# A change to a kernel

A Trainium2 kernel in raw Bass. Each change is traced through the code before it is run; then its result is given, and at the end why.

## The inputs

From the reference program:

~~~python
D_MODEL = 1024
BATCH = 1
SEQ = 1024
DEPTH = 2
DEC_BATCH = 8
DEC_SEQ = 1
PAST_LEN = 256
PAGE_SIZE = 128
N_A_LAYERS = DEPTH // 2
N_B_LAYERS = DEPTH - N_A_LAYERS
HG_HEADS = 8
HG_DK = D_MODEL // HG_HEADS
HG_DV = D_MODEL // HG_HEADS
CHUNK = 64
DA_HEADS = 4
DA_HEAD_DIM = D_MODEL // (2 * DA_HEADS)
Q_BLOCK = 128
N_BUCKETS = 32
MAX_DISTANCE = 128
D_FF = ((-(-8 * D_MODEL // 3)) + 255) // 256 * 256
EPS = 1e-6
kernel_name = 'yoco_hgrn2_diffattn_decode_step'
_drawn_inputs = setup_inputs
def setup_inputs(seed: int = 0) -> dict:
    key = jax.random.key(seed)
    ks = jax.random.split(key, 26)
    n_pages = PAST_LEN // PAGE_SIZE
    n_used = DEC_BATCH * n_pages
    n_pool = n_used + max(1, n_used // 4)
    f32 = jnp.float32
    def nrm(k, shape, scale):
        return jax.random.normal(k, shape, f32) * scale
    def gain(k, shape):
        return 1.0 + 0.02 * jax.random.normal(k, shape, f32)
    kv_shape = (n_pool, PAGE_SIZE, DA_HEADS, 2 * DA_HEAD_DIM)
    page_table = jax.random.permutation(ks[5], n_pool)[:n_used].reshape(DEC_BATCH, n_pages).astype(jnp.int32)
    return {
        'x_prompt': nrm(ks[0], (BATCH, SEQ, D_MODEL), 1.0),
        'x_sample': nrm(ks[1], (DEC_BATCH, DEC_SEQ, D_MODEL), 1.0),
        'cache_k': nrm(ks[2], kv_shape, 1.0),
        'cache_v': nrm(ks[3], kv_shape, 1.0),
        'state_hgrn': nrm(ks[4], (N_A_LAYERS, DEC_BATCH, HG_HEADS, HG_DK, HG_DV), 0.3),
        'page_table': page_table,
        'w_in_a': nrm(ks[6], (N_A_LAYERS, D_MODEL, 4 * D_MODEL), D_MODEL ** -0.5),
        'lower_bound': nrm(ks[7], (N_A_LAYERS + 1, D_MODEL), 0.1),
        'gnorm_a': gain(ks[8], (N_A_LAYERS, D_MODEL)),
        'w_out_a': nrm(ks[9], (N_A_LAYERS, D_MODEL, D_MODEL), D_MODEL ** -0.5),
        'w_q_b': nrm(ks[10], (N_B_LAYERS, D_MODEL, D_MODEL), D_MODEL ** -0.5),
        'lambda_q1': nrm(ks[11], (N_B_LAYERS, DA_HEAD_DIM), 0.1),
        'lambda_k1': nrm(ks[12], (N_B_LAYERS, DA_HEAD_DIM), 0.1),
        'lambda_q2': nrm(ks[13], (N_B_LAYERS, DA_HEAD_DIM), 0.1),
        'lambda_k2': nrm(ks[14], (N_B_LAYERS, DA_HEAD_DIM), 0.1),
        'subln_b': gain(ks[15], (N_B_LAYERS, 2 * DA_HEAD_DIM)),
        'w_out_b': nrm(ks[16], (N_B_LAYERS, D_MODEL, D_MODEL), D_MODEL ** -0.5),
        'kv_norm': gain(ks[17], (D_MODEL,)),
        'w_kv': nrm(ks[18], (D_MODEL, 2 * D_MODEL), D_MODEL ** -0.5),
        'rel_bias': nrm(ks[19], (N_BUCKETS, DA_HEADS), 0.5),
        'norm_mix': gain(ks[20], (DEPTH, D_MODEL)),
        'norm_ffn': gain(ks[21], (DEPTH, D_MODEL)),
        'w_gate_up': nrm(ks[22], (DEPTH, D_MODEL, 2 * D_FF), D_MODEL ** -0.5),
        'w_down': nrm(ks[23], (DEPTH, D_FF, D_MODEL), D_FF ** -0.5),
        'norm_final': gain(ks[24], (D_MODEL,)),
    }
def setup_inputs(seed=0):
    import zlib
    import numpy as np
    out = dict(_drawn_inputs(seed))
    spreads = {}
    factors = {'gnorm_a': 4.17,
     'lambda_q2': 64.0,
     'lambda_k2': 29.721,
     'subln_b': 28.805,
     'kv_norm': 2.875,
     'norm_ffn': 2.76,
     'norm_final': 7.886,
     'lambda_q1': 2.81}
    for name, (base, spread) in spreads.items():
        noise = np.random.default_rng([zlib.crc32(name.encode()), seed]).standard_normal(out[name].shape)
        drawn = base * np.exp(spread * noise) if base else spread * noise
        out[name] = __import__('jax').numpy.asarray(drawn.astype(out[name].dtype))
    for name, factor in factors.items():
        out[name] = (out[name] * factor).astype(out[name].dtype)
    return out
~~~

## The kernel

This version passes the check below. Parts that the changes do not touch are left out, as marked.

~~~python
import math
from contextlib import ExitStack
import numpy as np
import concourse.bass as bass
from concourse import mybir
F32 = mybir.dt.float32
F32R = mybir.dt.float32r
BF16 = mybir.dt.bfloat16
I32 = mybir.dt.int32
U16 = mybir.dt.uint16
ALU = mybir.AluOpType
ACT = mybir.ActivationFunctionType
AX = mybir.AxisListType.X
P = 128
D = 1024
C = D // P
SEQ = 1024
NB = SEQ // P
DEC = 8
T = SEQ + DEC
# ... lines 21 to 25 left out
AH = 4
PAST = 256
PAGE = 128
NPG = PAST // PAGE
# ... lines 30 to 36 left out
SLAB = 2048
# ... lines 38 to 51 left out
def build(nc, i, o):
    ctx = ExitStack()
    with ctx:
        base = (nc.sbuf_base + 63) // 64 * 64
        cursor = [base]
        def at(name, shape, dt, offset):
            return nc.alloc_sbuf_tensor_at(name, shape, dt, offset=offset)
        def place(name, shape, dt=F32):
            size = int(np.prod(shape[1:])) * (2 if dt == BF16 else 4)
            t = at(name, shape, dt, cursor[0])
# ... lines 62 to 64 left out
        X = place("resid", [P, C, T])
# ... lines 66 to 69 left out
        XH32 = at("act_hi_scratch", [P, C, T], F32, xh_at)
        XL32 = at("act_whole", [P, C, T], F32, xl_at)
        WST = place("w_stage", [P, SLAB])
# ... lines 73 to 77 left out
        ident = place("ident", [P, P])
# ... lines 79 to 92 left out
        frs = place("final_rstd", [P, NB + 1])
# ... lines 94 to 96 left out
        PT = place("page_ids", [1, DEC * NPG], I32)
        arena = (cursor[0] + 63) // 64 * 64
        assert arena + 65536 <= nc.sbuf_usable_end, (arena, nc.sbuf_usable_end)
# ... lines 100 to 102 left out
        q_rows = nc.dram_tensor("q_sample_rows", (DEC, D), F32, kind="Internal").ap()
        dist_rows = nc.dram_tensor("dist_rows", (AH, 384), F32, kind="Internal").ap()
        IO_BEFORE = (NB + 1, 0)
        def sem(name):
            return ctx.enter_context(nc.semaphore(name))
        w_hi = sem("w_hi")
        w_scaled = sem("w_scaled")
        w_split = sem("w_split")
# ... lines 111 to 117 stand in the diff
        whole_ready = sem("whole_ready")
        norm_sq = sem("norm_sq")
        hi_ready = sem("hi_ready")
        x_spilled = sem("x_spilled")
        norm_acc = sem("norm_acc")
# ... lines 123 to 178 left out
        d_halves = sem("d_halves")
        d_pe, d_act, d_dve = sem("d_pe"), sem("d_act"), sem("d_dve")
        D_PE = {"logit_full": 1, "bias_full": 2, "a_full": 3, "o_full": 4, "ss_full": 5}
        D_ACT = {"bias": 1, "exp": 2, "at": 3, "rows": 4, "sq": 5, "ss": 6, "rstd": 7, "hi": 9, "squares": 10}
# ... lines 183 to 221 left out
        d_products = sem("d_products")
# ... lines 223 to 225 left out
        dq_in = [sem(f"dq_in{s}") for s in range(2)]
        v_scaled = sem("v_scaled")
        v_summed = sem("v_summed")
        d_rel_in = sem("d_rel_in")
# ... lines 230 to 236 stand in the diff
        consts = sem("consts")
        vec_in = sem("vec_in")
        vec_full = sem("vec_full")
        lam_full = sem("lam_full")
        ys_full = sem("ys_full")
        vec_ready = sem("vec_ready")
# ... lines 243 to 248 left out
        OPENED = 1
# ... lines 250 to 259 left out
        S_Q = S_F0 + 3 * NPAIR
        S_KV, S_WOB, S_F1 = S_Q + 4, S_Q + 12, S_Q + 18
        NSLAB = S_F1 + 3 * NPAIR
        IN_ORDER = (0, 3, 1, 2)
        w = [arena]
        def part(name, shape, dt=F32):
            t = at(name, shape, dt, w[0])
            w[0] += int(np.prod(shape[1:])) * (2 if dt == BF16 else 4)
            assert w[0] <= arena + 65536
            return t
        xs = part("x_stage", [P, NB, D])
        xss = part("x_stage_sample", [DEC, D])
        w[0] = arena
        Q = [part(f"hg_q{s}", [P, T]) for s in range(2)]
        K = [part(f"hg_k{s}", [P, T]) for s in range(2)]
        G = [part(f"hg_gate{s}", [P, T]) for s in range(2)]
        F = part("hg_f", [P, T])
        V = part("hg_v", [P, T])
        O = part("hg_o", [P, T])
        assert w[0] >= arena + (NB + 1) * D * 4
# ... lines 280 to 288 left out
        SQ = at("squares", [P, SQN, T], F32, arena + 65536 - SQN * T * 4)
        w[0] = arena
# ... lines 291 to 293 left out
        w[0] = arena
        KTB, VTOK = [], []
# ... lines 296 to 298 left out
        VF = [part(f"v_feat{c}", [P, 384]) for c in range(2)]
# ... lines 300 to 302 left out
        BT = part("near_bias", [P, AH, 256])
        OSQ = part("o_square", [P, 256])
        QA = at("q_all", [P, C, T], F32, x_at)
        pb_at = arena + 16512 + 16384 + 3072 + 3072
        HK = at("hankel", [P, AH, 256], F32, pb_at)
# ... lines 308 to 314 stand in the diff
        QR = at("q_rows", [DEC, D], F32, pb_at + 12288)
        WHX = [at(f"w_hi_x{s}", [P, SLAB], F32R, arena + s * 16384) for s in range(2)]
        WLX = [at(f"w_lo_x{s}", [P, SLAB], F32R, arena + s * 16384 + 8192) for s in range(2)]
        w[0] = arena + 60544
        DOH = part("d_onehots", [NBUCKET + 1, PAST + 1])
        w[0] = arena + 61632
        DRB = part("d_rel", [NBUCKET + 1, AH])
        w[0] = arena + 61664
        DRX = part("d_rel_rows", [NBUCKET + 1, 2, AH, DEC])
        STS = part("d_scores_tok", [P, 2, 64])
        DPR = part("d_prod", [P, 64])
        DST = part("d_stats", [64, 8])
        w[0] = arena + 32896
        DB = part("d_bias", [64, PAST + 1])
        w[0] = arena + 32896 + 1056
        DLG = part("d_logits", [64, PAST + 1])
        w[0] = arena + 32896 + 2112
# ... lines 332 to 342 left out
        assert w[0] <= arena + 39936
        OR = at("o_rows", [DEC, D], F32, arena + 39936)
        RWS = [at(f"new_rows{s}", [DEC, D], F32, arena + 44032 + s * 4096) for s in range(2)]
        SQF = at("squares_b", [P, 3, SEQ], F32, arena + 52224)
        QR = at("q_rows", [DEC, D], F32, pb_at + 12288)
        YT = [at(f"y_rows{b}", [P, D], F32, arena + b * D * 4) for b in range(NB)]
        YS = at("y_rows_sample", [DEC, D], F32, arena + NB * D * 4)
# ... lines 350 to 359 left out
        def hi_before(ph):
            return C * SCALINGS.index(ph)
        def groups_before(ph):
            return 2 * C * NT // 2 * PROJECTIONS.index(ph)
        ROWS_A = [(), (), (0,), (2,), (), (), (), ()]
# ... lines 365 to 372 stand in the diff
        FILL_B = [(5,), (7,), (9,), (), (), (), (14,), ()]
        WOB_TILES = ([(s, 2 * s + m, t) for s in range(4) for m in range(2) for t in range(2)]
                     + [(s, (2 * s + m) % C, 2) for s in range(2, 6) for m in range(2)])
        def rows_a(h, n):
            return () if h == 0 else (LAST_ROWS_A if h == AH - 1 else ROWS_A)[n]
# ... lines 378 to 384 left out
        def _(sp):
            def slab(n, parts):
                sp.wait_ge(w_split, n + OPENED)
                for dst, src in parts:
                    sp.dma_start(dst, src).then_inc(w_staged, 16)
            st8 = WST[:].rearrange("p (k m n) -> p k m n", k=C, m=2)
            w_in = i["w_in_a"][0].rearrange("(k p) n -> p k n", p=P)
            wd_st = WST[:].rearrange("p (k n) -> p k n", k=2)
            def square(n0, count, wmat, start=0):
                src = wmat.rearrange("(k p) n -> p k n", p=P)
                st = WST[:].rearrange("p (k n) -> p k n", k=C)
                with sp.Fori(start, count) as j:
                    slab(j + n0, [(st[:, 4 * u:4 * u + 4, :], src[:, 4 * u:4 * u + 4, bass.ds(j * 256, 256)])
                                  for u in range(2)])
            def ffn(n0, l):
# ... lines 400 to 408 left out
                with sp.Fori(0, NPAIR - 1) as j:
# ... lines 410 to 414 left out
            for b in range(NB):
                sp.dma_start(xs[:, b, :], x_rows[b]).then_inc(chunk_in[b], 16)
            sp.dma_start(xss[:], i["x_sample"].rearrange("b a d -> (b a) d")).then_inc(xs_in, 16)
            with sp.Fori(0, HEADS) as h:
                for s in range(2):
                    slab(h * 2 + s, [(st8[:, :, u, :], w_in[:, :, bass.ds(h * P + IN_ORDER[2 * s + u] * D, P)])
                                     for u in range(2)])
            def out_early(n0, wmat, start, count):
                src = wmat.rearrange("(k p) n -> p k n", p=P)
                st = WST[:].rearrange("p (k n) -> p k n", k=C)
                with sp.Fori(start, count) as j:
# ... lines 426 to 435 left out
            w_out_b = i["w_out_b"][0].rearrange("(k p) n -> p k n", p=P)
            st = WST[:].rearrange("p (k n) -> p k n", k=C)
            def columns(n, src, c0):
                slab(n, [(st[:, 4 * u:4 * u + 4, :], src[:, 4 * u:4 * u + 4, c0:c0 + 256]) for u in range(2)])
# ... lines 440 to 446 stand in the diff
                pid = sp.value_load(PT[0:1, 2 * b + g:2 * b + g + 1], min_val=0, max_val=i["cache_k"].shape[0] - 1)
                sp.dma_start(dst[:], cache[bass.ds(pid, 1)].squeeze(0)).then_inc(signal, 16)
            def query(b):
                sp.dma_start(QBC[b % 2][:], bass.AP(q_rows.tensor, b * D, [[0, P], [1, D]])).then_inc(dq_in[b % 2], 16)
            def v_pages(b):
                for g in range(NPG):
                    page(vc, VPG[b % 4][g], v_page_in[b % 4], b, g)
            sp.wait_ge(pt_in, 16)
            sp.wait_ge(dq_stored, 16)
# ... lines 456 to 473 stand in the diff
            v_pages(0)
            v_pages(1)
            sp.wait_ge(pg_scored, DEC + OPENED)
            sp.wait_ge(d_halves, DEC)
            v_pages(2)
            v_pages(3)
            columns(S_WOB + 3, w_out_b, 768)
            for b in range(4, DEC):
                sp.wait_ge(pv_full, b - 3)
                v_pages(b)
            columns(S_WOB + 4, w_out_b, 0)
            columns(S_WOB + 5, w_out_b, 256)
            ffn(S_F1, 1)
            y_rows = o["y_prompt"].rearrange("a (b p) d -> (a b) p d", p=P)
            for b in range(NB):
                sp.wait_ge(io_copied[0], IO_BEFORE[0] + b + 1)
                sp.wait_ge(io_copied[1], IO_BEFORE[1] + b + 1)
                sp.dma_start(y_rows[b], YT[b][:]).then_inc(y_out[b % 2], 16)
            sp.wait_ge(io_copied[0], IO_BEFORE[0] + NB + 1)
            sp.dma_start(o["y_sample"].rearrange("b a d -> (b a) d"), YS[:]).then_inc(y_out[0], 16)
            sp.wait_ge(y_out[0], 16 * (NB // 2 + 1))
            sp.wait_ge(y_out[1], 16 * NB // 2)
        @block.gpsimd
        def _(pool):
            pool.sem_inc(w_split, 1)
# ... lines 499 to 504 left out
            step(g.memset(ident[:], 0.0))
            step(g.affine_select(out=ident[:], in_=ident[:], compare_op=ALU.not_equal, fill=1.0, base=0,
# ... lines 507 to 524 left out
            def split(n, cols=SLAB, gain=None):
                s = n % 2
                hi, lo = (WHX[n - S_WOB - 4], WLX[n - S_WOB - 4]) if S_WOB + 4 <= n < S_F1 else (WH[s], WL[s])
# ... lines 528 to 534 left out
                if gain is not None:
                    w3 = WST[:].rearrange("p (k n) -> p k n", k=C)
# ... lines 537 to 544 left out
                for part in parts:
                    last = g.tensor_tensor(hi[:, part], WST[:, part], ones[:, 0:1].to_broadcast([P, quarter]), ALU.mult)
                last.then_inc(w_hi, 1)
                pool.wait_ge(w_hi, n + 1)
                for part in parts:
                    last = g.tensor_tensor(lo[:, part], WST[:, part], hi[:, part], ALU.subtract)
                last.then_inc(w_split, 1)
# ... lines 552 to 573 left out
        def _(pe):
# ... lines 575 to 616 left out
            def ffn(ph, n0):
                F = 0 if ph == "f0" else 2 * NPAIR
                def gate_up(c, slot, n, downs, first=False):
                    pe.wait_ge(w_split, n + 1 + OPENED)
# ... lines 621 to 636 left out
                def down(p, par, slot, n, before):
                    pe.wait_ge(w_split, n + 1 + OPENED)
# ... lines 639 to 667 left out
            for b in range(NB):
# ... lines 669 to 671 left out
                for c in range(C):
                    last = pe.transpose(PS[:, 2 * (b % 3) + c // 4, c % 4 * P:(c % 4 + 1) * P], xs[:, b, c * P:(c + 1) * P], ident[:])
                last.then_inc(io_full[0], 1)
            pe.wait_ge(vec_in, 16 * 11)
            pe.transpose(PS[:, 7, 0:78], RS[0:78, 0:P], ident[0:78, 0:78]).then_inc(vec_full, 1)
            pe.wait_ge(xs_in, 16)
            pe.wait_ge(io_copied[0], 6)
            for c in range(C):
                last = pe.transpose(PS[:, 4, c * DEC:(c + 1) * DEC], xss[:, c * P:(c + 1) * P], ident[0:DEC, 0:DEC])
            last.then_inc(io_full[0], 1)
# ... lines 682 to 691 stand in the diff
                pe.wait_ge(w_split, n_slab + 1 + OPENED)
                pe.wait_ge(hg_free, idx + 1)
                group(s, m, t, t).then_inc(hg_full, 1)
                if m == 0 and t == 0:
                    retire(hg_full, idx)
# ... lines 697 to 705 left out
            def hg_turn_v(h):
# ... lines 707 to 709 left out
                for b in range(NB):
                    last = pe.transpose(PS[:, 5 + b // 4, (b % 4) * P:(b % 4 + 1) * P], V[:, b * P:(b + 1) * P], ident[:])
# ... lines 712 to 734 left out
            def hg_spread_v(h):
                pe.wait_ge(hg_vt_ready, h * 2 + 2)
                for b in range(DEC):
                    last = pe.matmul(PS[:, 5 + b // 4, (b % 4) * P:(b % 4 + 1) * P],
                                     V[:, SEQ + b:SEQ + b + 1].to_broadcast([P, P]), ident[:], start=True, stop=True)
                last.then_inc(hg_vb_full, 1)
            def hg_turn_k(h):
                pe.wait_ge(hg_spread_done, (h + 1) * NL)
                pe.wait_ge(hg_s1_ready, (h + 1) * DEC)
                for c in range(NB):
                    last = pe.transpose(PS[:, 5 + c // 4, (c % 4) * P:(c % 4 + 1) * P], K[h % 2][:, c * P:(c + 1) * P], ident[:])
# ... lines 746 to 759 left out
            def hg_output(h):
                pe.wait_ge(hg_s_ready, (h + 1) * (NL + 1))
                for c in range(NB):
                    dst, cs = PS[:, 3 + c // 4, (c % 4) * P:(c % 4 + 1) * P], slice(c * P, (c + 1) * P)
                    last = pe.matmul(dst, VT[:, c, :], SA[:, cs], start=True, stop=(c == 0))
                    if c:
                        pe.wait_ge(hg_state_ready, h * NB + c)
                        last = pe.matmul(dst, ST[:, c - 1, :], Q[h % 2][:, cs], start=False, stop=True)
                    if c % 4 == 3:
                        last.then_inc(hg_o_full, 1)
            def out_early(ph, n0, first, count, full, free, before):
                for g in range(first, first + count):
# ... lines 772 to 775 left out
                    pe.wait_ge(w_split, n + 1 + OPENED)
# ... lines 777 to 787 left out
            def out_late(ph, n, full, free):
# ... lines 789 to 791 left out
                pe.wait_ge(w_split, n + 1 + OPENED)
# ... lines 793 to 852 left out
            pe.wait_ge(w_split, 1 + OPENED)
# ... lines 854 to 860 left out
            pe.wait_ge(w_split, S_Q + 1 + OPENED)
# ... lines 862 to 866 left out
            for j in range(1, 4):
                pe.wait_ge(w_split, S_Q + j + 1 + OPENED)
# ... lines 869 to 873 left out
            def kv_group(g):
# ... lines 875 to 879 left out
                pe.wait_ge(w_split, n + 1 + OPENED)
# ... lines 881 to 988 left out
            def d_logits():
                pe.wait_ge(pg_scored, DEC + OPENED)
                pe.wait_ge(d_halves, DEC)
# ... lines 992 to 1004 left out
            def d_new_rows(s):
                pe.wait_ge(d_act, D_ACT["at"])
# ... lines 1007 to 1026 left out
            def wob_group(w):
# ... lines 1028 to 1032 left out
                pe.wait_ge(w_split, n + 1 + OPENED)
# ... lines 1034 to 1078 left out
            for b in range(NB + 1):
                dst, span = PS[0:P if b < NB else DEC, 3, b:b + 1], slice(b * P, min(T, (b + 1) * P))
# ... lines 1081 to 1091 left out
        def _(act):
# ... lines 1093 to 1101 left out
            act.dma_start(PT[:], bass.AP(i["page_table"].tensor, 0, [[DEC * NPG, 1], [1, DEC * NPG]])).then_inc(pt_in, 16)
# ... lines 1103 to 1105 left out
            for b in range(NB):
                act.wait_ge(chunk_in[b], 16)
                a.activation(XH32[:, b, 0:SEQ], xs[:, b, :], ACT.Square, accum_out=frs[:, b:b + 1]).then_inc(x_squared, 1)
            act.wait_ge(xs_in, 16)
            a.activation(XL32[0:DEC, 0, 0:SEQ], xss[:], ACT.Square, accum_out=frs[0:DEC, NB:NB + 1]).then_inc(x_squared, 1)
            act.wait_ge(x_squared, NB + 1)
            a.activation(frs[:, 0:NB], frs[:, 0:NB], ACT.Ln, bias=epst[:], scale=1.0 / D)
            a.activation(frs[0:DEC, NB:NB + 1], frs[0:DEC, NB:NB + 1], ACT.Ln, bias=epst[0:DEC, :], scale=1.0 / D).then_inc(x_squared, 1)
            act.wait_ge(x_squared, NB + 2)
            a.activation(frs[:, 0:NB], frs[:, 0:NB], ACT.Exp, scale=-0.5)
            a.activation(frs[0:DEC, NB:NB + 1], frs[0:DEC, NB:NB + 1], ACT.Exp, scale=-0.5).then_inc(x_squared, 1)
            act.wait_ge(vec_ready, 2)
# ... lines 1118 to 1121 left out
            def late_norm(ph):
                a.activation(lnt[:], epst[:], ACT.Ln)
                act.wait_ge(late_ss_full, 2 * LATE.index(ph) + 1)
                a.activation(RS[:, 0:SEQ], PS[:, 6:8, :].rearrange("p u n -> p (u n)"), ACT.Ln, bias=epst[:],
                             scale=1.0 / D).then_inc(late_ln, 1)
                act.wait_ge(late_ss_full, 2 * LATE.index(ph) + 2)
                a.activation(RS[:, SEQ:T], PS[:, 6, 0:DEC], ACT.Ln, bias=epst[:], scale=1.0 / D).then_inc(late_ln, 1)
# ... lines 1129 to 1134 left out
            def finish_projection(ph, norm_ph, gain):
                for m in range(C):
# ... lines 1137 to 1139 left out
                    a.activation(XH[:, m, :], X[:, m, :], ACT.Copy, scale=vec(gain)[:, m:m + 1]).then_inc(hi_ready, 1)
                    square(norm_ph, m)
            def finish_last():
                for m in range(C):
                    act.wait_ge(ffn_down_free, m * 3 + (2 * NPAIR * 12 + 24 * (NPAIR - 1) + 5))
                    square("fin", m)
                    a.activation(XL32[:, m, :], X[:, m, :], ACT.Copy, scale=vec(G_FIN)[:, m:m + 1]).then_inc(fin_ready, 1)
# ... lines 1147 to 1152 left out
            def split_hi(ph):
                for c in range(C):
                    act.wait_ge(whole_ready, whole_before(ph) + c + 1)
                    a.copy(XH[:, c, :], XL32[:, c, :]).then_inc(hi_ready, 1)
# ... lines 1157 to 1161 left out
            def hg_evacuate(h, q):
# ... lines 1163 to 1175 left out
                dst, func = ((Q[h % 2], ACT.Silu), (G[h % 2], ACT.Silu), (F, ACT.Sigmoid), (V, ACT.Copy))[r]
                act.wait_ge(hg_full, h * 12 + q + 1)
                a.activation(dst[:, tile(t)], PS[:, t, 0:TS], func).then_inc(hg_free, 1)
# ... lines 1179 to 1197 left out
            def hg_head(h, more):
                if not more:
                    act.wait_ge(hg_o_out, 16 * EARLY)
                    for c in range(EARLY):
                        act.dma_start(XL32[:, c, :], o_spill[:, c * T:(c + 1) * T]).then_inc(chunk_in[c], 16)
# ... lines 1203 to 1219 left out
                if not more:
# ... lines 1221 to 1224 left out
                    act.dma_start(XL32[:, EARLY, :], o_spill[:, EARLY * T:(EARLY + 1) * T]).then_inc(chunk_in[EARLY], 16)
# ... lines 1226 to 1264 left out
            def ffn(ph):
                F = 0 if ph == "f0" else 2 * NPAIR
# ... lines 1267 to 1301 left out
            def kv_copy(g):
                h, r = g // 12, g % 12
                t, u = r // 4, r % 4
                count, m = 3 if t < 2 else 2, 2 * h + u % 2
                blocks = slice(3 * t, 3 * t + count)
                turned = PS[:, 2, 0:count * P].rearrange("p (b n) -> p b n", b=count)
                if u < 2:
# ... lines 1309 to 1312 left out
                    a.copy(TKS[kk % 2][:, 0:count, :], turned).then_inc(kv_rows, 1)
                    act.wait_ge(kv_rows, g + 1)
                    act.dma_start(k_rows[:, blocks, m * P:(m + 1) * P], TKS[kk % 2][:, 0:count, :]).then_inc(k_out[kk % 2], 16)
                else:
                    dst = VTOK[h % 2][:, blocks, (u - 2) * P:(u - 1) * P]
# ... lines 1318 to 1320 left out
                    a.copy(dst, turned).then_inc(kv_rows, 1)
                    act.wait_ge(kv_rows, g + 1)
                    act.dma_start(v_rows[:, blocks, m * P:(m + 1) * P], dst).then_inc(v_out[h % 2], 16)
            def at_exps(i):
                n = i % NB
                act.wait_ge(at_max, i + 1)
                for e in range(2):
                    last = a.activation(PB[:, i % 2 + e, 0:(n + 1) * P], PB[:, i % 2 + e, 0:(n + 1) * P], ACT.Exp,
                                        bias=stat[:, i % 2, e:e + 1], accum_out=stat[:, i % 2, 2 + e:3 + e])
# ... lines 1330 to 1338 left out
            def at_square(i):
# ... lines 1340 to 1342 left out
                a.activation(OSQ[:].rearrange("p (c n) -> p c n", c=2), QA[:, 2 * h:2 * h + 2, n * P:(n + 1) * P], ACT.Square,
                             scale=1.0 / 16, accum_out=ms[:, n:n + 1]).then_inc(at_ms, 1)
# ... lines 1345 to 1349 left out
            def at_gain(i, bank=2, turned=0, at=0):
                h, n = i // NB, i % NB
                act.wait_ge(at_ot_turned, max(i + 1, turned) + OPENED)
                for c in range(2):
                    last = a.activation(QA[:, 2 * h + c, n * P:(n + 1) * P], PS[:, bank, at + c * P:at + (c + 1) * P],
                                        ACT.Copy, scale=lam[:, 4 + c:5 + c])
# ... lines 1356 to 1360 left out
                act.wait_ge(operand_split, hi_before("wob") + c + 1)
                if c >= 6:
                    act.wait_ge(late_split, c - 5)
                act.dma_start(X[:, c, :], x_spill[:, c * T:(c + 1) * T]).then_inc(chunk_in[c], 16)
            def d_half(b):
# ... lines 1366 to 1372 stand in the diff
            kv_copy(1)
            kv_copy(2)
            at_exps(0)
            act.wait_ge(dq_stored, 16)
            for item in range(AH * NB):
# ... lines 1378 to 1393 left out
                if h == AH - 1 and n in SCORES_MID:
                    d_half(SCORES_MID[n])
# ... lines 1396 to 1405 left out
                if h == AH - 1 and n in SCORES_END:
                    d_half(SCORES_END[n])
# ... lines 1408 to 1420 left out
            for n in range(EARLY_ROWS, NB):
                at_gain(LAST + n, bank=7, turned=AH * NB, at=256 * (n - EARLY_ROWS))
# ... lines 1423 to 1426 left out
            a.activation(DLG[:], DLG[:], ACT.Exp, bias=DST[:, 0:1], accum_out=DST[:, 1:2]).then_inc(d_act, 1)
# ... lines 1428 to 1430 left out
            a.copy(DAT[:], PS[:, 5, 0:P].rearrange("p (g n) -> p g n", g=NPG))
# ... lines 1432 to 1451 left out
            for j in range(C):
# ... lines 1453 to 1455 left out
                dst = SQF[:, (j - 1) % 3, :] if j else PS[:, 6:8, :].rearrange("p u n -> p (u n)")
                a.activation(dst, X[:, (j + 4) % C, 0:SEQ], ACT.Square).then_inc(norm_sq, 1)
            a.activation(SQS[:], X[:, :, SEQ:T], ACT.Square).then_inc(d_act, 1)
            for m in range(C):
                a.activation(XH[:, m, :], X[:, m, :], ACT.Copy, scale=vec(G_FFN1)[:, m:m + 1]).then_inc(hi_ready, 1)
# ... lines 1461 to 1465 left out
            a.activation(frs[:, 0:NB], PS[:, 3, 0:NB], ACT.Ln, bias=epst[:], scale=1.0 / D)
            a.activation(frs[0:DEC, NB:NB + 1], PS[0:DEC, 3, NB:NB + 1], ACT.Ln, bias=epst[0:DEC, :], scale=1.0 / D).then_inc(fin_ln, 1)
            act.wait_ge(fin_ln, 1)
            a.activation(frs[:, 0:NB], frs[:, 0:NB], ACT.Exp, scale=-0.5)
            a.activation(frs[0:DEC, NB:NB + 1], frs[0:DEC, NB:NB + 1], ACT.Exp, scale=-0.5).then_inc(fin_rs, 1)
            act.wait_ge(fin_rs, 1)
            for b in range(NB):
                act.wait_ge(io_full[0], IO_BEFORE[0] + b + 1)
                a.activation(YT[b][:, 0:512], PS[:, 4 + b % 2, :], ACT.Copy, scale=frs[:, b:b + 1]).then_inc(io_copied[0], 1)
            act.wait_ge(ys_full, 1)
            a.activation(YS[:], PS[0:DEC, 0:2, :].rearrange("p u n -> p (u n)"), ACT.Copy, scale=frs[0:DEC, NB:NB + 1]).then_inc(io_copied[0], 1)
        @block.vector
        def _(dve):
            v = nc.vector
            for signal in (at_logits, at_ot, pg_scored):
# ... lines 1481 to 1486 left out
            for b in range(NB):
                dve.wait_ge(io_full[0], b + 1)
                pair = 2 * (b % 3)
                v.tensor_copy(X[:, :, b * P:(b + 1) * P],
                              PS[:, pair:pair + 2, :].rearrange("p u (c n) -> p (u c) n", n=P)).then_inc(io_copied[0], 1)
# ... lines 1492 to 1494 left out
            v.tensor_tensor(lam[:, 7:8], CT[:, 76:77], CT[:, 77:78], ALU.mult).then_inc(vec_ready, 1)
            step(v.tensor_scalar(lam[:, 4:6], CT[:, SUBLN:SUBLN + 2], 1.0 - LAM_INIT, None, ALU.mult))
            step(v.tensor_tensor(tmp8[:, 8:16], vec(LB0), vec(LB1), ALU.max))
            v.tensor_tensor(tmp8[:, 0:8], vec(LB0), tmp8[:, 8:16], ALU.subtract)
            v.tensor_tensor(tmp8[:, 16:24], vec(LB1), tmp8[:, 8:16], ALU.subtract).then_inc(vec_ready, 1)
            dve.wait_ge(io_full[0], NB + 1)
# ... lines 1501 to 1508 stand in the diff
            step(v.tensor_tensor(XL32[:, :, SEQ:T], XL32[:, :, SEQ:T], PS[:, 4, 0:DEC].unsqueeze(1).to_broadcast([P, C, DEC]),
                                 ALU.mult))
            factor = PS[:, 6:8, :].rearrange("p u n -> p (u n)")
            def mix_rest(c):
                dve.wait_ge(hi_ready, c + 1)
                v.tensor_tensor(XL[:, c, :], XL32[:, c, :], XH[:, c, :], ALU.subtract).then_inc(operand_split, 1)
            for c in range(C):
                v.scalar_tensor_tensor(out=XL32[:, c, 0:SEQ], in0=factor, scalar=vec(G_MIX0)[:, c:c + 1], in1=X[:, c, 0:SEQ],
# ... lines 1517 to 1521 left out
            step(v.tensor_tensor(tmp8[:, 8:16], tmp8[:, 0:8], tmp8[:, 16:24], ALU.add))
            step(v.reciprocal(tmp8[:, 8:16], tmp8[:, 8:16]))
            step(v.tensor_tensor(lbv[:], tmp8[:, 0:8], tmp8[:, 8:16], ALU.mult))
            v.tensor_scalar(oml[:], lbv[:], -1.0, 1.0, ALU.mult, ALU.add).then_inc(lb_ready, 1)
            dve.wait_ge(vec_exp, 2)
            step(v.tensor_tensor(lam[:, 2:3], lam[:, 0:1], lam[:, 1:2], ALU.subtract))
            step(v.tensor_scalar(lam[:, 3:4], lam[:, 2:3], -1.0, -LAM_INIT, ALU.mult, ALU.add))
            dve.wait_ge(consts, 2)
            def sum_square(ph, c):
# ... lines 1531 to 1533 left out
                v.tensor_tensor(RS[:], SQ[:, 0, :] if c == 1 else RS[:], SQ[:, c % SQN, :], ALU.add).then_inc(norm_acc, 1)
# ... lines 1535 to 1537 left out
            def out_add(first, count, full, free):
                for g in range(first, first + count):
                    m, t = g // 3, g % 3
                    dve.wait_ge(full, g + 1)
                    v.tensor_tensor(X[:, m, tile(t)], X[:, m, tile(t)], PS[:, t, 0:TS], ALU.add).then_inc(free, 1)
# ... lines 1543 to 1546 left out
            def finish_projection(ph, norm_ph, gain):
                base = groups_before(ph)
                for m in range(C):
                    for t in range(NT):
                        q = NT * m + t
                        dve.wait_ge(proj_full, base + q + 1 + OPENED)
                        v.tensor_tensor(X[:, m, tile(t)], X[:, m, tile(t)], PS[:, q % 6, 0:TS], ALU.add).then_inc(proj_free, 1)
# ... lines 1554 to 1567 left out
            def hg_totals(h, l):
                fine = TOT[l] if l else F
                n = SEQ >> (l + 1)
                pair = fine[:, 0:2 * n].rearrange("p (n u) -> p n u", u=2)
# ... lines 1572 to 1574 left out
                v.tensor_tensor(TOT[l + 1][:], pair[:, :, 0], pair[:, :, 1], ALU.mult).then_inc(hg_tot, 1)
# ... lines 1576 to 1592 left out
            def hg_sample(h, b):
                dve.wait_ge(hg_vb_full, h + 1)
                dve.wait_ge(hg_s0f, h + 1)
                v.scalar_tensor_tensor(out=S0[:, b, :], in0=PS[:, 5 + b // 4, (b % 4) * P:(b % 4 + 1) * P],
                                       scalar=K[h % 2][:, SEQ + b:SEQ + b + 1], in1=S0[:, b, :], op0=ALU.mult,
                                       op1=ALU.add).then_inc(hg_s1_ready, 1)
            def hg_state(h, c):
# ... lines 1600 to 1605 left out
                else:
                    dve.wait_ge(hg_tot, (h + 1) * NL)
                    dve.wait_ge(hg_state_ready, h * NB + c)
                    v.scalar_tensor_tensor(out=ST[:, c, :], in0=ST[:, c - 1, :], scalar=TOT[NL][:, c:c + 1], in1=kv,
                                           op0=ALU.mult, op1=ALU.add).then_inc(hg_state_ready, 1)
# ... lines 1611 to 1654 left out
            def ffn(ph):
                F = 0 if ph == "f0" else 2 * NPAIR
# ... lines 1657 to 1671 left out
                def add_pair(p, norm_ph=None, rest=None):
                    dve.wait_ge(ffn_down_free, p * 24 + (F * 12 + 2))
                    for m in range(C):
                        for t in range(NT):
                            q = 3 * m + t
                            dve.wait_ge(ffn_down_full, p * 24 + (F * 12 + q + 1) + OPENED)
                            v.tensor_tensor(X[:, m, tile(t)], X[:, m, tile(t)], PS[:, 6 + q % 2, 0:TS],
                                            ALU.add).then_inc(ffn_down_free, 1)
# ... lines 1680 to 1723 left out
            def kv_take(g):
# ... lines 1725 to 1727 left out
                count = min(SEQ, cols.stop) - cols.start
                dve.wait_ge(kv_full, g + 1)
                if u < 2:
                    dst = KTB[h % 2][:, u, cols.start:cols.start + count]
                else:
                    dst = VF[u - 2][:, 0:count]
                    if g >= 4:
                        dve.wait_ge(kv_turned, g - 3)
                if t == 2:
                    v.tensor_tensor((KS, VSF)[u // 2][:, m, :], PS[:, g % 2, count:count + DEC], RS[:, SEQ:T], ALU.mult)
                v.tensor_tensor(dst, PS[:, g % 2, 0:count], RS[:, cols.start:cols.start + count], ALU.mult).then_inc(kv_free, 1)
            both = PS[:, 3:7, :].rearrange("p (c b) n -> p c (b n)", c=2)
            def at_logit(i):
# ... lines 1741 to 1746 left out
                if near:
                    v.tensor_scalar(pb[:, :, 0:near], both[:, :, 0:near], SCALE, c31[:, h:h + 1], ALU.mult, ALU.add)
                for e in range(2):
                    last = v.scalar_tensor_tensor(out=pb[:, e, near:width], in0=both[:, e, near:width], scalar=SCALE,
                                                  in1=BT[:, h, 256 - (width - near):256], op0=ALU.mult, op1=ALU.add)
                last.then_inc(at_logits, 1)
                dve.wait_ge(at_logits, i + 1 + OPENED)
                v.tensor_reduce(stat[:, i % 2, 0:2], pb[:, :, 0:width], AX, ALU.max, negate=True).then_inc(at_max, 1)
            def at_weights(i):
# ... lines 1756 to 1765 left out
                v.scalar_tensor_tensor(out=p0, in0=p1, scalar=st[:, 5:6], in1=p0, op0=ALU.mult, op1=ALU.add).then_inc(at_a, 1)
# ... lines 1767 to 1771 left out
            def at_variance(h, cols=slice(0, NB)):
                dve.wait_ge(at_ms, (h - 1) * NB + cols.stop)
                v.tensor_tensor(rfac[:, cols], ms[:, cols], s0e[:, h - 1, cols], ALU.add).then_inc(at_var, 1)
# ... lines 1775 to 1783 left out
            def d_prepare():
# ... lines 1785 to 1790 left out
                step(v.tensor_copy(DST[32:64, 3:4], lam[32:64, 3:4]))
                dve.wait_ge(q_sample, 1)
                dve.wait_ge(kv_free, 12 * AH)
                for c in range(2):
                    last = v.tensor_tensor(DPR[:].rearrange("p (c h b) -> p c h b", c=2, h=AH)[:, c],
# ... lines 1796 to 1809 stand in the diff
            at_weights(0)
            for item in range(AH * NB):
                h, n = item // NB, item % NB
                if item + 1 < AH * NB:
                    at_logit(item + 1)
# ... lines 1815 to 1820 left out
                if h == AH - 1 and n in SCORES_MID:
                    page_scores(SCORES_MID[n])
# ... lines 1823 to 1833 left out
                if h == AH - 1 and n in SCORES_END:
                    page_scores(SCORES_END[n])
# ... lines 1836 to 1843 left out
            def page_values(b):
# ... lines 1845 to 1851 left out
                for h in range(AH):
                    part = slice(256 * h, 256 * (h + 1))
                    last = v.scalar_tensor_tensor(out=slot[0][:, part], in0=slot[1][:, part],
                                                  scalar=DAS[:, 1, h * DEC + b:h * DEC + b + 1], in1=slot[0][:, part],
                                                  op0=ALU.mult, op1=ALU.add)
                last.then_inc(v_summed, 1)
            def wob_add(w):
# ... lines 1859 to 1862 left out
                v.tensor_tensor(X[:, m, cols], X[:, m, cols], PS[:, w % 3, 0:cols.stop - cols.start], ALU.add).then_inc(wob_free, 1)
# ... lines 1864 to 1867 left out
            step(v.scalar_tensor_tensor(out=DLG[:], in0=PS[0:64, 3, 0:PAST + 1], scalar=SCALE, in1=DB[:],
                                        op0=ALU.mult, op1=ALU.add))
            v.tensor_reduce(DST[:, 0:1], DLG[:], AX, ALU.max, negate=True).then_inc(d_dve, 1)
# ... lines 1871 to 1874 left out
            v.tensor_scalar(DDG[:], ident[0:64, 0:64], DLG[:, PAST:PAST + 1], None, ALU.mult).then_inc(d_dve, 1)
# ... lines 1876 to 1881 left out
            dve.wait_ge(d_act, D_ACT["at"])
            v.tensor_tensor(DAS[:], DAT[:, :, 0:32], DAT[:, :, 32:64], ALU.add)
            v.tensor_tensor(DANS[:], DAN[:, 0:32], DAN[:, 32:64], ALU.add).then_inc(d_dve, 1)
# ... lines 1885 to 1895 left out
            v.tensor_tensor(DO[:].rearrange("p c b -> p (c b)"), DT1[:].rearrange("p c b -> p (c b)"), PS[:, 7, 0:64],
                            ALU.add).then_inc(d_dve, 1)
            wob_add(12)
            dve.wait_ge(d_act, D_ACT["ss"])
            v.tensor_tensor(DRS[:], rows(DSQ[:], 0), rows(DSQ[:], 1), ALU.add).then_inc(d_dve, 1)
# ... lines 1901 to 1911 left out
            def sum_prompt(c):
                dve.wait_ge(norm_sq, nth("ffn1") * C + c + 1)
                dve.wait_ge(norm_acc, nth("ffn1") * (C - 1) + c - 1)
                v.tensor_tensor(total if c + 1 < C else RS[:, 0:SEQ], total, SQF[:, (c - 1) % 3, :], ALU.add).then_inc(norm_acc, 1)
# ... lines 1916 to 1927 left out
            for b in range(NB):
                dve.wait_ge(io_full[1], IO_BEFORE[1] + b + 1)
                v.tensor_scalar(YT[b][:, 512:1024], PS[:, 6 + b % 2, :], frs[:, b:b + 1], None, ALU.mult).then_inc(io_copied[1], 1)
# ... lines 1931 to 1953 left out
~~~

## The check

Each version is built for the chip and then run in the instruction-level simulator with its race detector on. The run must end, and the outputs must be finite and agree with the reference within bounds. A version can fail by a data race, a semaphore race, a deadlock, NaN or inf, wrong values, a read of memory that it has not written, or a refusal by the build. The simulator fills memory that was never written with NaN and refuses most reads of bytes that still belong to an earlier tile.

## Change 1, to the kernel above

~~~diff
--- before.py
+++ after.py
@@ -111,7 +111,6 @@
         w_staged = sem("w_staged")
         w_used = sem("w_used")
         x_squared = sem("x_squared")
-        x_diag = sem("x_diag")
         lb_ready = sem("lb_ready")
         norm_ss_full = sem("norm_ss_full")
         operand_split = sem("operand_split")
@@ -230,7 +229,7 @@
         pt_in = sem("pt_in")
         pv_full = sem("pv_full")
         pg_scored = sem("pg_scored")
-        k_page_in = sem("k_page_in")
+        k_page_in = [sem(f"k_page_in{s}") for s in range(2)]
         v_page_in = [sem(f"v_page_in{s}") for s in range(4)]
         xs_in = sem("xs_in")
         const_step = sem("const_step")
@@ -308,7 +307,8 @@
         OH = at("onehots", [NBUCKET + 1, 384 + PAST + 1], F32, pb_at + 4096)
         RBX = at("rel_rows", [NBUCKET + 1, AH], F32, pb_at + 8192)
         DR = at("dist_vals", [AH, 384], F32, pb_at + 8256)
-        KPG = [at(f"k_page{g}", [P, D], F32, arena + g * 4096) for g in range(NPG)]
+        KPG = [[at(f"k_page{g}", [P, D], F32, arena + g * 4096) for g in range(NPG)], [WST[:, g * D:(g + 1) * D] for g in range(NPG)]]
+        KPAIR = (0, 1, 0, 1, 0, 1, 0, 0)
         QBC = [at(f"d_q_all{s}", [P, D], F32, arena + 8192 + s * 4096) for s in range(2)]
         VPG = [[at(f"v_page{s}{g}", [P, D], F32, arena + 4096 * (2 * (s % 2) + g) + (16448 if s < 2 else 0)) for g in range(NPG)]
                for s in range(4)]
@@ -365,8 +365,8 @@
         ROWS_B = [(), (), (1,), (3,), (4,), (5,), (6,), (7,)]
         LAST_ROWS_A = [(), (), (0,), (2,), (4,), (6,), (), ()]
         LAST_ROWS_B = [(), (), (1,), (3,), (5,), (7,), (), ()]
-        SCORES_MID = {1: 0, 3: 3, 5: 6}
-        SCORES_END = {1: 1, 2: 2, 3: 4, 4: 5, 5: 7}
+        SCORES_MID = {1: 0, 2: 2, 3: 4, 4: 6, 5: 7}
+        SCORES_END = {1: 1, 2: 3, 3: 5}
         LAST = (AH - 1) * NB
         EARLY_ROWS = 6
         FILL_A = [(4,), (6,), (8,), (10,), (11,), (12,), (13,), (15,)]
@@ -440,7 +440,6 @@
             for h in range(AH):
                 columns(S_KV + 2 * h, w_kv, 256 * h)
                 columns(S_KV + 2 * h + 1, w_kv, D + 256 * h)
-            columns(S_WOB, w_out_b, 0)
             kc = i["cache_k"].rearrange("n t h d -> n t (h d)")
             vc = i["cache_v"].rearrange("n t h d -> n t (h d)")
             def page(cache, dst, signal, b, g):
@@ -456,18 +455,28 @@
             sp.wait_ge(at_av_full, 3 * NB + OPENED)
             sp.wait_ge(v_out[0], 16 * 12)
             sp.wait_ge(kv_turned, 36)
+            def k_pages(b):
+                pair = KPAIR[b]
+                users = [u for u in range(b) if KPAIR[u] == pair]
+                if users:
+                    sp.wait_ge(pg_scored, users[-1] + 1 + OPENED)
+                page(kc, KPG[pair][0], k_page_in[pair], b, 0)
+                if users:
+                    sp.wait_ge(d_halves, users[-1] + 1)
+                page(kc, KPG[pair][1], k_page_in[pair], b, 1)
             query(0)
-            for b in range(DEC):
-                if b:
+            k_pages(0)
+            query(1)
+            sp.wait_ge(w_split, S_WOB + OPENED)
+            for b in range(1, DEC):
+                k_pages(b)
+                if b + 1 < DEC and b:
                     sp.wait_ge(pg_scored, b + OPENED)
-                page(kc, KPG[0], k_page_in, b, 0)
-                if b:
-                    sp.wait_ge(d_halves, b)
-                page(kc, KPG[1], k_page_in, b, 1)
-                if b + 1 < DEC:
                     query(b + 1)
-                if b == 5:
-                    columns(S_WOB + 1, w_out_b, 256)
+                if b == 6:
+                    sp.wait_ge(d_halves, 6)
+                    columns(S_WOB, w_out_b, 0)
+            columns(S_WOB + 1, w_out_b, 256)
             columns(S_WOB + 2, w_out_b, 512)
             sp.wait_ge(at_av_full, AH * NB + OPENED)
             sp.wait_ge(v_out[1], 16 * 12)
@@ -682,10 +691,10 @@
             pe.wait_ge(vec_ready, 1)
             pe.matmul(PS[:, 5, 0:2], ones[:], lam[:, 6:8], start=True, stop=True).then_inc(lam_full, 1)
             for b in range(NB):
-                pe.wait_ge(x_diag, b + 1)
+                pe.wait_ge(vec_ready, 2 + b + 1)
                 pe.matmul(PS[:, 6 + b // 4, b % 4 * P:(b % 4 + 1) * P], ones[:], XL32[:, C - 1, b * P:(b + 1) * P],
                           start=True, stop=True)
-            pe.wait_ge(x_diag, NB + 1)
+            pe.wait_ge(vec_ready, 2 + NB + 1)
             pe.matmul(PS[:, 4, 0:DEC], ones[0:DEC, :], XL32[0:DEC, C - 1, SEQ:T], start=True, stop=True).then_inc(norm_ss_full, 1)
             pe.wait_ge(consts, 2)
             def hg_group(n_slab, s, m, t, idx):
@@ -1366,7 +1375,8 @@
                 act.wait_ge(d_products, b + 1)
                 for m in range(C):
                     r = m % 2 * 32 + m // 2 * DEC + b
-                    last = a.activation(KPG[1][:, m * P:(m + 1) * P], KPG[1][:, m * P:(m + 1) * P], ACT.Copy, accum_out=STS[:, 1, r:r + 1])
+                    part = KPG[KPAIR[b]][1][:, m * P:(m + 1) * P]
+                    last = a.activation(part, part, ACT.Copy, accum_out=STS[:, 1, r:r + 1])
                 last.then_inc(d_halves, 1)
             kv_copy(0)
             q_rows_out()
@@ -1501,8 +1511,8 @@
             v.tensor_copy(X[:, :, SEQ:T], PS[:, 4, 0:64].rearrange("p (c n) -> p c n", c=C)).then_inc(io_copied[0], 1)
             dve.wait_ge(x_squared, NB + 3)
             for b in range(NB):
-                v.tensor_scalar(XL32[:, C - 1, b * P:(b + 1) * P], ident[:], frs[:, b:b + 1], None, ALU.mult).then_inc(x_diag, 1)
-            v.tensor_scalar(XL32[0:DEC, C - 1, SEQ:T], ident[0:DEC, 0:DEC], frs[0:DEC, NB:NB + 1], None, ALU.mult).then_inc(x_diag, 1)
+                v.tensor_scalar(XL32[:, C - 1, b * P:(b + 1) * P], ident[:], frs[:, b:b + 1], None, ALU.mult).then_inc(vec_ready, 1)
+            v.tensor_scalar(XL32[0:DEC, C - 1, SEQ:T], ident[0:DEC, 0:DEC], frs[0:DEC, NB:NB + 1], None, ALU.mult).then_inc(vec_ready, 1)
             dve.wait_ge(io_copied[0], NB + 1)
             dve.wait_ge(norm_ss_full, 1)
             step(v.tensor_tensor(XL32[:, :, SEQ:T], X[:, :, SEQ:T], vec(G_MIX0).unsqueeze(2).to_broadcast([P, C, DEC]), ALU.mult))
@@ -1796,14 +1806,15 @@
                                            rows(QS[:], c), rows(KS[:], c), ALU.mult)
                 last.then_inc(d_dve, 1)
             def page_scores(b):
-                dve.wait_ge(k_page_in, 32 * (b + 1))
+                pages, pair = KPG[KPAIR[b]], KPAIR[b]
+                dve.wait_ge(k_page_in[pair], 32 * (KPAIR[:b].count(pair) + 1))
                 dve.wait_ge(dq_in[b % 2], 16 * (b // 2 + 1))
                 for g in (1, 0):
-                    last = v.tensor_tensor(KPG[g][:], KPG[g][:], QBC[b % 2][:], ALU.mult)
+                    last = v.tensor_tensor(pages[g][:], pages[g][:], QBC[b % 2][:], ALU.mult)
                     last.then_inc(d_products if g else d_product, 1)
                 dve.wait_ge(d_product, b + 1)
                 dst = STS[:, 0, :].rearrange("p (c h b) -> p h c b", c=2, h=AH)[:, :, :, b]
-                v.tensor_reduce(dst, KPG[0][:].rearrange("p (h c n) -> p h c n", h=AH, c=2), AX, ALU.add).then_inc(pg_scored, 1)
+                v.tensor_reduce(dst, pages[0][:].rearrange("p (h c n) -> p h c n", h=AH, c=2), AX, ALU.add).then_inc(pg_scored, 1)
             for g in range(4):
                 kv_take(g)
             at_logit(0)
~~~

### Trace

**Step 1. Inventory, in diff order.**
- `x_diag` is removed.
- `k_page_in` becomes two semaphores. The total number of semaphores is unchanged (one removed, one added).
- `KPG` becomes two pairs: the old arena pair, and two slices of `WST`. `KPAIR` is new.
- `SCORES_MID` and `SCORES_END` are reordered; both ACT and DVE use them.
- SP: `columns(S_WOB, ...)` moves from before the pages to iteration b=6. `k_pages` is new, `query(1)` moves, a `w_split` wait is added, and `columns(S_WOB + 1, ...)` moves after the loop.
- PE: the waits on `x_diag` become waits on `vec_ready` with offset 2.
- ACT: `d_half` takes its page from `KPG[KPAIR[b]]`.
- DVE: the nine diagonal writes increment `vec_ready`. `page_scores` selects pair and semaphore.

**Step 2. Do the `vec_ready` counts match?** On DVE the printed increments are `lam[:, 7:8]` to 1 and `tmp8[:, 16:24]` to 2, then eight diagonals to 3..10 and the sample diagonal to 11. PE waits `2 + b + 1`: b=0 wants 3, b=4 wants 7, b=7 wants 10, and then `2 + NB + 1` = 11. The older waits (PE at 1, ACT at 2) are met by the same first two increments as before. All printed increments come from VectorE, whose queue is strict FIFO, so no later one can stand in for an earlier one. Lines 1492 to 1494 are partly hidden, but the old waits at 1 and 2 fix the meaning of those values. The counts agree.

**Step 3. Are the new operands legal and of the right size?** `WST` is `[P, SLAB]` F32 with SLAB=2048 and D=1024. The slices are therefore 0:1024 and 1024:2048, exactly filling the tile. Each is `[128, 1024]`, as the arena page is. The later `[:]`, `[:, m * P:(m + 1) * P]` and `.rearrange` act on a 2-D access pattern, and `w_in[:, :, ...]` already indexes such a view. The DVE product has all operands in SBUF starting at partition 0, so no quadrant mismatch arises. The local name `part` in `d_half` hides the allocator only inside that function. No space is added.

**Step 4. Can page 1 land in `WST` while GpSimd still reads a weight slab?** The last slab staged before the pages is S_WOB-1, the last KV slab. Its last reader is `g.tensor_tensor(lo[:, part], WST[:, part], ...)` with `last.then_inc(w_split, 1)`. With the opening increment, `w_split` is S_WOB+1 when it is done. SP runs `sp.wait_ge(w_split, S_WOB + OPENED)` = S_WOB+1 before `k_pages(1)`. `k_pages(0)` uses the arena pair and does not need it. Slab S_WOB is not yet staged, so Pool cannot go further. The wait closes this.

**Step 5. Does reuse of each pair wait for both readers?** `pg_scored` after batch b is b+2; `d_halves` is b+1.
- b=1: pair 1, no users, free by step 4.
- b=2: pair 0, last user 0. Page 0 waits `pg_scored` 2, page 1 waits `d_halves` 1.
- b=3: pair 1, last user 1. Waits 3 and 2.
- b=5: last user 3. Waits 5 and 4.
- b=6: last user 4. Waits 6 and 5.
- b=7: pair 0, users 0, 2, 4, 6. Waits 8 and 7.

Page 0 is read last by the reduce that increments `pg_scored`; page 1 is last touched by ACT, which increments `d_halves` after waiting on `d_products`. Each overwrite follows its own last reader.

**Step 6. Can a page wait be met by the wrong DMAs?** `32 * (KPAIR[:b].count(pair) + 1)` gives pair 0: 32, 64, 96, 128, 160 for b=0, 2, 4, 6, 7; pair 1: 32, 64, 96 for b=1, 3, 5. The DMA page warns that two in-flight transfers sharing a semaphore can fill each other's count. Here the next batch of a pair is issued only after the previous one was scored, so after its full count. Within a batch the two pages share a count but the wait asks for both. The split semaphore is in fact required, since batches 0 and 1 may now be in flight together, and it is present.

**Step 7. Are the query buffers safe?** `query(0)` and `query(1)` fill `QBC[0]` and `QBC[1]`, disjoint from pair 0 (arena+0..8192 against 8192..16384), after the same attention waits as before. At b=1 SP waits `pg_scored` 2, then `query(2)` overwrites `QBC[0]`, whose reader was batch 0. At b=2 it waits 3, then `query(3)` overwrites `QBC[1]`, read by batch 1. At b=6 it waits 7 and issues `query(7)`. `dq_in` targets of `16 * (b // 2 + 1)` never overlap two flights.

**Step 8. Does slab S_WOB overwrite a live page in `WST`?** Pair 1's last batch is 5. At b=6 SP has passed `pg_scored` 7 (batch 5 scored) and then `d_halves` 6 (batch 5 copied by ACT), before `columns(S_WOB, ...)`. Batches 6 and 7 use the arena, so later slabs may own `WST`. S_WOB+1 still has its own `w_split` wait for split of S_WOB. The placement of batch 7 in pair 0 is what makes this work.

**Step 9. Is there a cycle?** Scores run as 0,1 at n=1; 2,3 at n=2; 4,5 at n=3; 6 at n=4; 7 at n=5, in numeric order and identically on ACT and DVE. Scoring b=2 at n=2 mid needs ACT's half 0 from n=1 mid. b=4 needs half 2 from n=2 mid. b=6 needs half 4 from n=3 mid, and b=7 needs half 6 from n=4 mid. Each dependence reaches a whole item back, whereas the old order needed half b-1, half an item back in places. SP for b=2 has `query(2)` issued at iteration 1, and for b=3 has `query(3)` at iteration 2, so no scoring waits on something issued behind it. The new `w_split` value was already demanded earlier by the old `columns(S_WOB)`.

**Step 10. Could PE need slab S_WOB inside the last head?** It now comes only after batch 5, at n=3 end. The call sites of `wob_group` are left out. The output projection contracts over all heads, and `columns(S_WOB + 2, ...)` was already behind the pages. Nothing printed makes DVE's items up to n=3 depend on S_WOB. This remains the unseen part.

**Step 11. Are the value pages safe?** `VPG[2]` and `VPG[3]` cover arena+0..16384 and still follow `pg_scored` DEC+OPENED and `d_halves` DEC. `VPG[0]` and `VPG[1]` start at arena+16448, clear of pair 0 and the queries.

**Step 12. Weighing.** No fault was found. The riskiest new access is the page DMA into `WST`, closed on entry by `sp.wait_ge(w_split, S_WOB + OPENED)` and on exit by `sp.wait_ge(d_halves, 6)` with `pg_scored` 7. The residual risk is a hidden PE wait on S_WOB. The forecast is that the version passes.

Verdict before the run: it passes the check (chance of passing: 88 in 100).

### Result

The version passed the check. It also gave the right result on a Trainium2 chip.

## Why change 1 passed

A near version failed with a data race:

~~~text
RaceCondition: Single-core race (core 0)
WRITE(w_stage_54) without proper synchronization with prior op WRITE(w_stage_54) which is Activation instruction #780, but this WRITE is only synchronized with Activation instructions through #772. The current op is SDMA packets on HWDGE queue of SP (qSPDynamicHW) engines 0,1,2,3,4,5,6,7,8,9,10,11,12,13,14,15 (#164 on engine 0).
Prior Instruction I-22804 : ACT Activation wait:S[d_products]>=6 out=[dt.float32@w_stage_54_set+1024:[[2048, 128], [1, 128]], dt.float32@d_scores_tok_154_set+69:[[128, 128], [1, 1]]] in=[dt.float32@w_stage_54_set+1024:[[2048, 128], [1, 128]], 0, 1, 0] func=ActivationFunctionType.Copy 
[cut]
~~~

From that version to this one:

~~~diff
--- before.py
+++ after.py
@@ -366,6 +366,6 @@
         LAST_ROWS_A = [(), (), (0,), (2,), (4,), (6,), (), ()]
         LAST_ROWS_B = [(), (), (1,), (3,), (5,), (7,), (), ()]
-        SCORES_MID = {1: 0, 3: 3, 5: 6}
-        SCORES_END = {1: 1, 2: 2, 3: 4, 4: 5, 5: 7}
+        SCORES_MID = {1: 0, 2: 2, 3: 4, 4: 6, 5: 7}
+        SCORES_END = {1: 1, 2: 3, 3: 5}
         LAST = (AH - 1) * NB
         EARLY_ROWS = 6
@@ -475,4 +475,5 @@
                     query(b + 1)
                 if b == 6:
+                    sp.wait_ge(d_halves, 6)
                     columns(S_WOB, w_out_b, 0)
             columns(S_WOB + 1, w_out_b, 256)
~~~

The easiest place to break is the handover of `WST` from page pair 1 back to weight slabs. `KPAIR` makes batch 5 its last user. At b=6, SP first passes `pg_scored` 7, which shows that DVE has scored batch 5. For page 1 it shows only that DVE's product is done. The last user of that page is ACT's `d_half(5)`, which rewrites it in place and then increments `d_halves` to 6. The added `sp.wait_ge(d_halves, 6)` covers that before `columns(S_WOB, w_out_b, 0)` writes `WST`.

The near version lacks that line. Its message names an SP DMA write against an ACT Activation on `w_stage` at offset 1024, which is page 1, with `S[d_products]>=6` and score column 69 = 64 + 5: batch 5, m=0. SP had waited only for `d_halves` 5, through `k_pages(6)`.

The deciding rule, from the code and the message, is that a wait on one reader's semaphore does not order a second engine's access that this reader had not itself waited for. On entry, `sp.wait_ge(w_split, S_WOB + OPENED)` holds the first page back until Pool has split the previous slab. The reordered score schedule in the near diff is not needed for this explanation. Its effect alone was not run.

The trace in hindsight. Step 8 decided it: `pg_scored` 7 plus `d_halves` 6 before `columns(S_WOB)`, exactly the wait whose absence raced. Step 4 closes the entry and step 5 the reuse by both readers; their counts hold on recount, including the unlisted b=4, with waits 4 and 3. Step 10 rested on the left-out `wob_group` call sites, and step 2 partly on hidden lines 1492 to 1494. The pass settles both doubts for the simulator, and the right result on the chip agrees.

To carry over. When a staging buffer is lent to data that two engines finish separately, check that the queue taking it back waits on each engine's last use, not only on the semaphore of one.
